# A change to a kernel

A Trainium2 kernel in Tile. Each change is traced through the code before it is run; then its result is given, and at the end why.

## The inputs

From the reference program:

~~~python
D_MODEL = 1024
BATCH = 1
SEQ = 512
DEPTH = 1
EPS = 1e-6
D_FF = 2816
FFN_RES_WEIGHT = 0.5
CONV_DIM = D_MODEL
CONV_K = 3
GLA_HEADS = 4
GLA_DK = D_MODEL // 2 // GLA_HEADS
GLA_DV = D_MODEL // GLA_HEADS
GLA_QK = GLA_HEADS * GLA_DK
GLA_V = GLA_HEADS * GLA_DV
GATE_RANK = 16
GATE_TAU = 16.0
CHUNK = 64
IN_SIZES = (CONV_DIM, CONV_DIM, CONV_DIM, GLA_QK, GLA_QK, GLA_V, GATE_RANK, GLA_V, D_MODEL, D_MODEL)
IN_COLS = sum(IN_SIZES)
SPLIT_POINTS = tuple(int(s) for s in np.cumsum(IN_SIZES)[:-1])
kernel_name = 'hybrid_conv_gla_macaron_block'
_drawn_inputs = setup_inputs
def setup_inputs(seed: int = 0) -> dict:
    key = jax.random.key(seed)
    ks = jax.random.split(key, 20)
    f32 = jnp.float32
    def nrm(k, shape, fan_in):
        return jax.random.normal(k, shape, f32) * (fan_in ** -0.5)
    def gain(k, shape):
        return 1.0 + 0.02 * jax.random.normal(k, shape, f32)
    L = DEPTH
    return {
        'x': jax.random.normal(ks[0], (BATCH, SEQ, D_MODEL), f32),
        'norm_ffn1_g': gain(ks[1], (L, D_MODEL)),
        'ffn1_w_gu': nrm(ks[2], (L, D_MODEL, 2 * D_FF), D_MODEL),
        'ffn1_w_down': nrm(ks[3], (L, D_FF, D_MODEL), D_FF),
        'norm_mix_g': gain(ks[4], (L, D_MODEL)),
        'w_in': nrm(ks[5], (L, D_MODEL, IN_COLS), D_MODEL),
        'conv_w': nrm(ks[6], (L, CONV_K, CONV_DIM), CONV_K),
        'gate_w_up': nrm(ks[7], (L, GATE_RANK, GLA_QK), GATE_RANK),
        'gate_b': 0.1 * jax.random.normal(ks[8], (L, GLA_QK), f32),
        'gla_norm_g': gain(ks[9], (L, GLA_V)),
        'w_out_conv': nrm(ks[10], (L, CONV_DIM, D_MODEL), CONV_DIM),
        'w_out_gla': nrm(ks[11], (L, GLA_V, D_MODEL), GLA_V),
        'w_o': nrm(ks[12], (L, D_MODEL, D_MODEL), D_MODEL),
        'norm_ffn2_g': gain(ks[13], (L, D_MODEL)),
        'ffn2_w_gu': nrm(ks[14], (L, D_MODEL, 2 * D_FF), D_MODEL),
        'ffn2_w_down': nrm(ks[15], (L, D_FF, D_MODEL), D_FF),
        'final_norm_g': gain(ks[16], (D_MODEL,)),
    }
def setup_inputs(seed=0):
    import zlib
    import numpy as np
    out = dict(_drawn_inputs(seed))
    spreads = {}
    factors = {'norm_ffn1_g': 4.843,
     'norm_mix_g': 2.903,
     'gate_b': 4.974,
     'gla_norm_g': 101.154,
     'norm_ffn2_g': 36.029,
     'final_norm_g': 23.427}
    for name, (base, spread) in spreads.items():
        noise = np.random.default_rng([zlib.crc32(name.encode()), seed]).standard_normal(out[name].shape)
        drawn = base * np.exp(spread * noise) if base else spread * noise
        out[name] = __import__('jax').numpy.asarray(drawn.astype(out[name].dtype))
    for name, factor in factors.items():
        out[name] = (out[name] * factor).astype(out[name].dtype)
    return out
~~~

## The kernel

This version passes the check below. Parts that the changes do not touch are left out, as marked.

~~~python
from contextlib import ExitStack
import concourse.bass as bass
import concourse.tile as tile
from concourse import mybir
from concourse.masks import make_identity
from concourse._compat import with_exitstack
F32 = mybir.dt.float32
F32R = mybir.dt.float32r
I32 = mybir.dt.int32
AF = mybir.ActivationFunctionType
ALU = mybir.AluOpType
ENG = mybir.EngineType
P = 128
S = 512
D = 1024
KD = D // P
DFF = 2816
KF = DFF // P
# ... lines 19 to 24 left out
NTB = S // P
EPS = 1e-6
TAU = 16.0
CB, CC, CU, QO, KO, VO = 0, 1024, 2048, 3072, 3584, 4096
# ... lines 29 to 34 left out
def k_parts(kt):
    return [(k0, min(8, kt - k0)) for k0 in range(0, kt, 8)]
def single(mat, kt, col):
    return [(mat, k0, nk, (col,), P) for k0, nk in k_parts(kt)]
def group(mat, kt, cols, slow=False):
    parts = [(0, 1), (1, 1)] if slow else [(0, 2)]
    parts += [(k0, 2) for k0 in range(2, kt, 2)]
    return [(mat, k0, nk, tuple(cols), P) for k0, nk in parts]
def full(mat, kt):
    return [(mat, k, 1, (0,), 1024) for k in range(kt)]
def unit_cols(u):
    return u[2] * len(u[3]) * u[4]
HW = 256
def order(firsts):
    seq = []
    n = len(firsts)
    for i, s in enumerate(firsts):
        if i == 0:
            seq += [(s, "m1"), (s, "p2")]
        seq += [(s, "q6"), (s, "p5"), (s, "q7")]
        if i + 1 < n:
            t = firsts[i + 1]
            seq += [(t, "m1"), (s, "p4")]
            seq += [(t, "p2"), (s, "p3")] if i + 2 < n else [(s, "p3")]
        else:
            seq += [(s, "p2"), (s, "p4"), (s, "p3")]
    return seq
PLAIN1, PLAIN2 = 4, 4
PLAN = []
STEPS = []
ENDS = []
def units(us):
    for u in us:
        STEPS.append((len(PLAN), None))
        PLAN.append(u)
def sets(mat, pairs):
    firsts = []
    for cols in pairs:
        firsts.append(len(PLAN))
        PLAN.extend((mat, 4 * j, 4, (c,), HW) for c in cols for j in range(2))
    STEPS.extend(order(firsts))
# ... lines 76 to 81 stand in the diff
        subs = []
        for u in range(2):
            subs.append(len(PLAN))
            PLAN.extend((mat, 8 * w + 4 * j + 2 * u, 2, (col + 512 * c,), 512)
                        for c in range(2) for j in range(2))
        for p in SEQ:
            STEPS.extend((n, p) for n in subs)
def ffn_plan(up, down, plain, slow):
    units(group(up, KD, (0, DFF, P, DFF + P), slow))
    for f in range(2, plain):
        units(single(up, KD, f * P))
        units(single(up, KD, DFF + f * P))
    sets(up, [(s * HW, DFF + s * HW) for s in range(plain // 2, KF // 2)])
    wide_sets(down, WIDE)
    units(full(down, KF)[8 * WIDE :])
    ENDS.append(len(STEPS))
def mixer_plan():
    units(group("w_in", KD, (QO, KO, QO + P, KO + P)))
    for h in (2, 3):
        units(single("w_in", KD, QO + h * P))
        units(single("w_in", KD, KO + h * P))
    wide_sets("w_in", 1, VO)
    base = {"ga": GA, "gb": GB, "cb": CB, "r": RO}
    sets("w_in", [(CC + i * HW, CU + i * HW) if n == "conv" else
                  (base[n] + 2 * i * HW, base[n] + (2 * i + 1) * HW) for n, i in MSETS])
    for d in range(KD):
        units(single("w_out_conv", KD, d * P))
    sets("w_out_gla", [(4 * i * P, (4 * i + 2) * P) for i in range(2)])
# ... lines 110 to 112 left out
    ENDS.append(len(STEPS))
# ... lines 114 to 119 left out
def block_kernel(ctx: ExitStack, tc: tile.TileContext, xT, vecs, gf, gup, wgl, wts, out):
# ... lines 121 to 125 left out
    cnt = [0]
    pools = {}
    def phase(odd, **bufs):
        stack = ExitStack()
        for n, b in bufs.items():
            pools[n] = stack.enter_context(
                tc.tile_pool(name=n if n != "small" else odd, bufs=b, reuse_waits="tile"))
        return stack
    def tile_of(pool, shape, dtype=F32):
        cnt[0] += 1
        return pools[pool].tile(shape, dtype, tag=pool, name=f"{pool}{cnt[0]}")
    def T(dtype=F32):
        return tile_of("tp", [P, S], dtype)
    def MM():
        cnt[0] += 1
        return ps.tile([P, S], F32, tag="mm", name=f"mm{cnt[0]}")
    def AUX():
        cnt[0] += 1
        return pa.tile([P, S], F32, tag="aux", name=f"aux{cnt[0]}")
    ones = front.tile([P, P], F32, tag="ones", name="ones")
    fill = front.tile([P, 24], F32, tag="fill", name="fill")
    nc.gpsimd.memset(fill, 0.0)
    nc.gpsimd.memset(ones, 1.0)
    warm = AUX()
    for i in range(WARM):
        nc.tensor.matmul(warm[:, :P], ones, ones, start=True, stop=True)
    warm_act = front.tile([P, 1], F32, tag="warm_act", name="warm_act")
    nc.scalar.activation(warm_act, ones[:, 0:1], AF.Silu)
    vec = front.tile([P, NVEC], F32, tag="vec", name="vec")
    nc.scalar.dma_start(vec, vecs)
    dram = ctx.enter_context(tc.tile_pool(name="dram", bufs=1, space=bass.MemoryType.DRAM))
    def big(name):
        return keep.tile([P, KD, S], F32, tag="X", name=name)
    XS = [big("X")]
    x = [XS[0][:, k] for k in range(KD)]
    for n, b in (("wh", 3), ("wl", 3), ("op", 14)):
        pools[n] = ctx.enter_context(tc.tile_pool(name=n, bufs=b))
    acc_row = ctx.enter_context(tc.tile_pool(name="acc_row", bufs=1))
    class Weights:
        def __init__(self, ahead):
            self.ahead = ahead
            self.issued = 0
            self.taken = 0
            self.end = 0
            self.ready = []
# ... lines 171 to 178 stand in the diff
                if p == "m1":
                    after = STEPS[i - 1][1] is not None and PLAN[STEPS[i - 1][0]][4] > HW
                    wait = PLAN[n][4] == HW and after
                    self.loads.setdefault(max(lo, i - (8 if wait else first)), []).append(n)
                    first = 6
                    self.sums.setdefault(max(lo + 3, i - 3), []).append(n)
            self.fetch(lo)
        def fetch(self, at):
# ... lines 187 to 213 stand in the diff
                raw = self.raw[n]
            else:
                a11, a12, a21, a22, s3 = self.raw[n]
                raw = {"m1": a11, "p2": a12, "q6": a11, "p5": a21, "q7": s3, "p4": a22,
                       "p3": a12}[p]
            late = at >= len(STEPS) - TAIL or ENDS[0] - TAIL <= at < ENDS[0] - 2
            h = tile_of("op" if late else "wh", [P, 1024], F32R)
            l = tile_of("op" if late else "wl", [P, 1024], F32R)
            self.cast = nc.scalar.copy(h[:, :w], raw[:, :w]).ins
# ... lines 223 to 229 stand in the diff
            self.ready.append((h, l))
        def take(self, unit=None):
            n, p = STEPS[self.taken]
            assert unit is None or PLAN[n] == unit, (PLAN[n], unit)
            while self.issued < self.end and self.issued <= self.taken + self.ahead:
                self.issue()
            self.taken += 1
            return self.ready.pop(0)
    W = Weights(2)
    ident = front.tile([P, P], F32, tag="ident", name="ident")
    make_identity(nc, ident)
    ones_r = front.tile([P, P], F32R, tag="ones_r", name="ones_r")
    nc.gpsimd.tensor_copy(ones_r, ones)
    def mm3(o, wh, wl, ah, al, first, last):
        nc.tensor.matmul(o, wh, ah, start=first, stop=False)
        nc.tensor.matmul(o, wh, al, start=False, stop=False)
        nc.tensor.matmul(o, wl, ah, start=False, stop=last)
    def mm_single(mat, kt, col, ah, al):
        o = MM()
        for u in single(mat, kt, col):
            h, l = W.take(u)
            for i in range(u[2]):
                k = u[1] + i
                mm3(o, h[:, i * P : (i + 1) * P], l[:, i * P : (i + 1) * P],
                    ah[k], al[k], k == 0, k == kt - 1)
        return o
    def mm_group(mat, kt, cols, ah, al, extra=None, slow=False):
        o = [MM() for _ in cols]
        n = len(cols)
        for u in group(mat, kt, cols, slow):
            h, l = W.take(u)
            for i in range(u[2]):
                k = u[1] + i
                for j, (w, a) in enumerate(((h, ah), (h, al), (l, ah))):
                    for c in range(n):
                        s = (i * n + c) * P
                        nc.tensor.matmul(o[c], w[:, s : s + P], a[k], start=k == 0 and j == 0,
                                         stop=k == kt - 1 and j == 2)
                if extra is not None:
                    extra(k)
        return o
    def split(v):
        h = T(F32R)
        l = T(F32R)
        nc.scalar.copy(h, v)
        nc.vector.tensor_tensor(out=l, in0=v, in1=h.bitcast(F32), op=ALU.subtract)
        return h, l
    def halves(dtype):
        t = tile_of("op", [P, 1024], dtype)
        return t[:, :S], t[:, S:]
    class Norm:
        def __init__(self, goff):
            self.goff = goff
            self.h, self.l = [], []
        def add(self, k, sooner=False):
            xh, xl = self.h, self.l
            if k == 0:
                self.acc = acc_row.tile([P, S], F32, tag="acc", name=f"acc{self.goff}")
            if k % 2 == 0:
                xh.extend(halves(F32R))
                xl.extend(halves(F32R))
            g = vec[:, self.goff + k : self.goff + k + 1]
            if sooner and k == 0:
                nc.vector.tensor_scalar(out=xh[k], in0=x[k], scalar1=g, scalar2=None,
                                        op0=ALU.mult)
            else:
                nc.scalar.activation(xh[k], x[k], AF.Copy, scale=g)
            nc.vector.scalar_tensor_tensor(
                out=xl[k], in0=x[k], scalar=g, in1=xh[k].bitcast(F32),
                op0=ALU.mult, op1=ALU.subtract,
            )
            if k == 0:
                nc.scalar.activation(self.acc, x[k], AF.Square)
            else:
                sq = T()
                nc.scalar.activation(sq, x[k], AF.Square)
                nc.vector.tensor_tensor(out=self.acc, in0=self.acc, in1=sq, op=ALU.add)
        def finish(self):
            return rstd_rows([self.acc], D)[0]
    def rstd_rows(accs, width):
        n = len(accs)
        cnt[0] += 1
        i = cnt[0]
        def small(tag):
            t = front.tile([P, HEADS * 16], F32, tag=tag, name=f"{tag}{i}")
            return t[:, : 16 * n]
        v, s, r, q = small("st_v"), small("st_s"), small("st_r"), small("st_q")
        for a, acc in enumerate(accs):
# ... lines 318 to 332 left out
                t.rearrange("p (b c) -> p b c", c=32),
                r[:, 16 * a : 16 * (a + 1)].unsqueeze(2).to_broadcast([P, 16, 32]))
            row = acc_row.tile([P, S], F32, tag="row", name=f"row{i}") if n == 1 else T()
            nc.vector.transpose(row, t)
            rows.append(row)
        return rows
    def newton_rsqrt(r, v, s, q):
        nc.scalar.activation(s, v, AF.Sqrt)
        nc.vector.reciprocal(s, s)
        nc.vector.tensor_tensor(out=q, in0=s, in1=s, op=ALU.mult)
        nc.vector.tensor_tensor(out=q, in0=q, in1=v, op=ALU.mult)
        nc.vector.tensor_scalar(out=q, in0=q, scalar1=-0.5, scalar2=1.5,
                                op0=ALU.mult, op1=ALU.add)
        nc.vector.tensor_tensor(out=r, in0=s, in1=q, op=ALU.mult)
    def mul(out_, a, b, eng=None):
        (eng or nc.vector).tensor_tensor(out=out_, in0=a, in1=b, op=ALU.mult)
    class Set:
        def __init__(self, group_, done):
            self.group = group_
            self.done = done
            self.bank = {}
            self.v = {}
        def run(self, p):
            b = {"m1": "b", "p2": "a", "q6": "b", "p5": "c", "q7": "b", "p4": "b", "p3": "c"}[p]
            fresh = b not in self.bank
            if fresh:
                self.bank[b] = MM()
            o = self.bank[b]
            bh, bl = self.group.get(p)
            h, l = W.take()
            for k in range(4):
                for e in range(2):
                    s = slice(k * HW + e * P, k * HW + (e + 1) * P)
                    t = slice(k * HW, (k + 1) * HW)
                    to = o[:, e * HW : (e + 1) * HW]
                    for j, (ww, aa) in enumerate(((h, bh), (h, bl), (l, bh))):
                        nc.tensor.matmul(to, ww[:, s], aa[:, t],
                                         start=fresh and k == 0 and e == 0 and j == 0,
                                         stop=k == 3 and j == 2, skip_group_check=True)
            if p == "m1" and self.forked:
                self.bank["a"] = MM()
                nc.scalar.copy(self.bank["a"], o)
            elif p in ("m1", "q6", "q7"):
                v = T()
                nc.scalar.copy(v, o)
                self.v[p] = v
            self.done(self, p)
        def first(self):
            if self.forked:
                return self.bank["a"]
            t = T()
            nc.vector.tensor_tensor(out=t, in0=self.bank["a"], in1=self.v["m1"], op=ALU.add)
            return t
    class Operands:
        ORDER = ("m1", "p2", "p5", "q6", "q7", "p4", "p3")
        def __init__(self, b):
            self.b = b
            self.parts = {}
            self.sums = set()
        def sum(self, p):
            b = self.b
            v = b(*{"m1": (0, 0), "p2": (1, 0), "p5": (0, 0), "q6": (0, 0), "q7": (0, 1),
                    "p4": (1, 0), "p3": (1, 1)}[p])
            if p not in self.sums:
                self.sums.add(p)
                if p == "p5":
# ... lines 399 to 402 left out
                if p == "q7":
                    nc.vector.tensor_tensor(out=v, in0=b(1, 1), in1=v, op=ALU.subtract)
                if p == "p4":
# ... lines 406 to 408 left out
        def make(self, p):
            if p in self.parts:
                return
            i = self.ORDER.index(p)
# ... lines 413 to 415 left out
            h, l = (tile_of("op", [P, 1024], F32R) for _ in range(2))
            hv, lv = (t.rearrange("p (k t) -> p k t", t=HW) for t in (h, l))
# ... lines 418 to 422 left out
    class DownOperands:
# ... lines 424 to 432 left out
        def make(self, p):
            if p in self.parts:
                return
            b = self.b
            if p == "q6":
                self.minus(b(1, 1), b(0, 1))
            if p == "q7":
                self.minus(b(0, 1), b(0, 0))
            if p == "p4":
                self.minus(b(0, 1), b(1, 0))
            v = b(*{"m1": (0, 0), "p5": (0, 1), "q6": (0, 1), "p2": (1, 0), "q7": (0, 0),
                    "p3": (1, 1), "p4": (1, 0)}[p])
            h, l = (tile_of("op", [P, 1024], F32R) for _ in range(2))
            hv, lv = (t.rearrange("p (k t) -> p k t", t=HW) for t in (h, l))
            nc.scalar.copy(hv, v)
            nc.vector.tensor_tensor(out=lv, in0=v, in1=hv.bitcast(F32), op=ALU.subtract)
            self.parts[p] = (h, l)
        def get(self, p):
            return self.parts[p]
    def natural_set(ops, banks, done, ahead=1):
        used = {"a"}
        for at, p in enumerate(SEQ):
            for q in SEQ[at : at + ahead + 1]:
                ops.make(q)
            n = {"m1": "b", "p2": "a", "q6": "b", "p5": "c", "q7": "b", "p4": "b", "p3": "c"}[p]
            fresh = n not in used
            used.add(n)
            o = banks[n]
            bh, bl = ops.get(p)
            for u in range(2):
                h, l = W.take()
                for i in range(2):
                    k = 2 * u + i
                    wh, wl = (a[:, i * 512 : (i + 1) * 512] for a in (h, l))
                    for t in range(2):
                        s = slice(k * HW + t * P, k * HW + (t + 1) * P)
                        nc.tensor.matmul(o[t], bh[:, s], wh, start=fresh and k == 0,
                                         stop=False, skip_group_check=True)
                        nc.tensor.matmul(o[t], bh[:, s], wl, start=False, stop=False,
                                         skip_group_check=True)
                        nc.tensor.matmul(o[t], bl[:, s], wh, start=False, stop=k == 3,
                                         skip_group_check=True)
            done(p, o)
    def run_sets(make, ahead=2, hooks={}):
        at = W.taken
        seq = []
        while STEPS[at + len(seq)][1] is not None and PLAN[STEPS[at + len(seq)][0]][4] == HW:
            seq.append(STEPS[at + len(seq)])
        sets = {n: None for n, _ in seq}
        number = {n: i for i, n in enumerate(sets)}
        for n, i in number.items():
            sets[n] = make(i)
            sets[n].forked = i > 0
        for i, (n, p) in enumerate(seq):
            for n_, p_ in seq[i : i + ahead + 1]:
                sets[n_].group.make(p_)
            sets[n].run(p)
            for f in hooks.get((number[n], p), ()):
                f()
    def ffn(up, down, norm, nxt, plain, at):
        xh, xl = norm.h, norm.l
        rows = []
        def finish(k):
            if k == at:
                rows.append(norm.finish())
        o = mm_group(up, KD, (0, DFF, P, DFF + P), xh, xl, extra=finish, slow=nxt is not None)
        row = rows[0]
        xn, xn_tile = {}, []
        def normed(j, l):
            if (j, l) not in xn:
                t = slice(l * HW, (l + 1) * HW)
                if not xn:
                    xn_tile.append(tile_of("hidw", [P, 4, 4, HW]))
# ... lines 506 to 515 left out
        hid = []
        wides = []
        def new_hid():
            i = len(hid)
            if i < 4 * WIDE:
                if i % 4 == 0:
                    wides.append(tile_of("hidw", [P, 8, S]))
                hid.append(wides[-1][:, 2 * (i % 4) : 2 * (i % 4) + 2])
            else:
                hid.append(tile_of("hid", [P, 2, S]))
            return hid[-1]
        def plain_pair(f, g, u):
# ... lines 528 to 533 left out
            mul(hid[-1][:, f % 2], s, t)
        xo.make("m1")
        plain_pair(0, o[0], o[1])
        xo.make("p2")
        plain_pair(1, o[2], o[3])
        for f in range(2, plain):
            g = mm_single(up, KD, f * P, xh, xl)
            u = mm_single(up, KD, DFF + f * P, xh, xl)
            if f == 2:
                xo.make("p5")
# ... lines 544 to 547 left out
        def down_operands(w):
            return DownOperands(
                lambda j, l: wides[w][:, 4 * j : 4 * j + 4, l * HW : (l + 1) * HW])
        def up_set(i):
            h = new_hid()
            def done(s, p):
                bank, v = s.bank, s.v
                if p == "p2":
                    s.g1 = T()
                    nc.scalar.activation(s.g1, s.first(), AF.Silu)
                if p == "q7":
                    u2 = T()
                    nc.vector.scalar_tensor_tensor(out=u2, in0=bank["c"], scalar=-1.0, in1=v["q7"],
                                                   op0=ALU.mult, op1=ALU.subtract)
                    s.u2 = u2
                if p == "p4":
                    nc.vector.scalar_tensor_tensor(
                        out=h[:, :, :HW], in0=pair(bank["b"]), scalar=-1.0, in1=pair(s.g1),
                        op0=ALU.mult, op1=ALU.mult)
                if p == "p3":
# ... lines 568 to 570 left out
                    mul(h[:, :, HW:], pair(s.u2), pair(g2))
                    if nxt is None and i < KD:
# ... lines 573 to 578 left out
        def pair(t):
            return t.rearrange("p (e t) -> p e t", t=HW)
        run_sets(up_set)
        def split_hid(k):
            h, l = (tile_of("op", [P, 2, S], F32R) for _ in range(2))
            t = hid[k // 2]
# ... lines 585 to 587 left out
        down_product(full(down, KF), split_hid, downs, nxt)
    def natural(i):
        X = XS[-1]
        o = AUX()
        for t in range(NTB):
            nc.tensor.transpose(o[:, t * P : (t + 1) * P], X[:, i, t * P : (t + 1) * P], ident)
        nc.scalar.copy(X[:, i], o)
    def down_product(us, split_hid, downs, nxt):
        X = XS[-1]
        def block(c, l):
            return X[:, 4 * c : 4 * c + 4, l * HW : (l + 1) * HW].rearrange(
# ... lines 599 to 601 left out
        S_ = {}
        def add(c, l, t, bank, scale):
            at = 2 * l + t, c
            if nxt is not None and at not in S_:
                S_[at] = T()
                nc.scalar.activation(S_[at], bank, AF.Copy, scale=2 * scale)
                return
            if nxt is not None:
                nc.vector.scalar_tensor_tensor(out=S_[at], in0=bank, scalar=2 * scale,
                                               in1=S_[at], op0=ALU.mult, op1=ALU.add)
                return
            x_ = block(c, l)[:, t]
            nc.vector.scalar_tensor_tensor(out=x_, in0=grid(bank), scalar=scale, in1=x_,
                                           op0=ALU.mult, op1=ALU.add)
        A = [MM(), MM()]
        def run_wide(w):
            banks = {"a": A, "b": [(MM, AUX)[w % 2]() for _ in range(2)], "c": [MM(), MM()]}
            def done(p, o):
                for t in range(2):
                    if p == "m1" and w == 0:
                        nc.scalar.copy(A[t], o[t])
                    elif p == "m1":
                        add(0, 0, t, o[t], 0.5)
                    elif p == "q6":
                        add(0, 1, t, o[t], 0.5)
                    elif p in ("p5", "q7"):
                        add(1, 1, t, o[t], -0.5)
                    elif p == "p4":
                        add(1, 0, t, o[t], -0.5)
                    elif p == "p3" and w < WIDE - 1:
                        add(0, 1, t, o[t], 0.5)
            natural_set(downs[w], banks, done)
            return banks["c"]
        for w in range(WIDE):
            C = run_wide(w)
        gr = []
        for e in range(0 if nxt else 2):
            g = acc_row.tile([P, S], F32, tag=("acc", "row")[e], name=f"gr{e}")
            nc.sync.dma_start(g, gf[:, 512 * e : 512 * (e + 1)].to_broadcast([P, 512]))
            gr.append(g)
        o = [[A[0], MM()], [A[1], MM()], [C[0], AUX()], [C[1], AUX()]]
        def mm(t, e, k, w, hl):
            wh, wl = (a[:, 512 * e : 512 * (e + 1)] for a in w)
            a, b = (v[:, k % 2, t * P : (t + 1) * P] for v in hl)
            nc.tensor.matmul(o[t][e], a, wh, start=k == K0 and e == 1, stop=False,
                             skip_group_check=True)
            nc.tensor.matmul(o[t][e], a, wl, start=False, stop=False, skip_group_check=True)
            nc.tensor.matmul(o[t][e], b, wh, start=False, stop=k == KF - 1,
                             skip_group_check=True)
        K0 = 8 * WIDE
        for k in range(K0, KF - TAIL):
            if k % 2 == 0:
                hl = split_hid(k)
            w = W.take(us[k])
            for t in range(NTB):
                for e in range(2):
                    mm(t, e, k, w, hl)
        w = [W.take(u) for u in us[KF - TAIL :]]
        hl = [split_hid(k) for k in range(KF - TAIL, KF, 2)]
        if nxt is not None:
            def back(i):
                o_ = MM()
                for t in range(NTB):
                    nc.tensor.transpose(o_[:, t * P : (t + 1) * P],
                                        S_[t, i // 4][:, i % 4 * P : (i % 4 + 1) * P], ident)
                nc.vector.scalar_tensor_tensor(out=x[i], in0=o_, scalar=0.5, in1=x[i],
                                               op0=ALU.mult, op1=ALU.add)
                nxt.add(i)
            for e in range(2):
                for t in range(NTB):
                    for i in range(TAIL):
                        mm(t, e, KF - TAIL + i, w[i], hl[i // 2])
                    if e == 1 and t % 2 == 0:
                        turned = halves(F32)
                    to = turned[t % 2] if e else S_[t, e]
                    nc.vector.tensor_tensor(out=to, in0=o[t][e], in1=S_[t, e], op=ALU.add)
                    S_[t, e] = to
                    if e == 1:
                        back(t)
            nxt.late = [lambda i=i: back(i) for i in range(NTB, KD)]
            return
        fin = []
        ys = [[] for _ in range(NTB)]
        def blocks(t):
            return t.rearrange("p (d i) -> p d i", i=P)
        last = NTB - 1
        def part(t, e, acc):
            for i in range(TAIL):
                mm(t, e, KF - TAIL + i, w[i], hl[i // 2])
# ... lines 691 to 710 left out
        def store(t):
# ... lines 712 to 716 left out
            (nc.scalar if t == last else nc.sync).dma_start(out[t, 1], ys[t][1])
        with tc.manual_schedule(engines={ENG.PE, ENG.DVE, ENG.Activation}):
            early = front.tile([P, 1], F32, tag="early", name="early")
            nc.scalar.activation(early, hl[-1][1][:, 1, 0:1].bitcast(F32), AF.Square)
            nc.scalar.activation(early, early, AF.Sqrt)
            for t in range(NTB):
# ... lines 723 to 732 left out
            store(last)
    def mixer(norm, nxt):
        xh, xl = norm.h, norm.l
        cpool = pools["small"]
        xs = dram.tile([KD, P, S], F32, tag="xs", name="xs")
        gates_d = {n: dram.tile([KD, P, S], F32, tag=n, name=n) for n in ("ga", "gb")}
        for k in range(NTB):
            nc.gpsimd.dma_start(xs[k], x[k])
        Y = [tile_of("y", [P, 2, S + 2]) for _ in range(4)]
# ... lines 742 to 745 left out
        QK = [two(0), two(1)] + [tile_of("qk", [P, 2, S]) for _ in range(2)]
        V0 = [two(2), two(3)]
        vt = [[V0[t // 2][:, t % 2] for t in range(NTB)],
              [tile_of("v", [P, S]) for _ in range(NTB)]]
        def G_tile(i, dtype=F32):
            cnt[0] += 1
            return pools["g"].tile([P, S], dtype, tag=f"g{i}", name=f"g{i}_{cnt[0]}")
        sc = pools["g"].tile([P, S], F32, tag="sc", name="sc")
        reset = pools["g"].tile([P, S], F32, tag="reset", name="reset")
        gup_w = pools["g"].tile([P, S], F32R, tag="gup_w", name="gup_w")
        glr = pools["g"].tile([P, S], F32R, tag="glr", name="glr")
# ... lines 757 to 788 left out
        def gate_k(k):
            if k < NTB:
                norm.late[k]()
                nc.gpsimd.dma_start(xs[NTB + k], x[NTB + k])
# ... lines 793 to 797 left out
        qk = mm_group("w_in", KD, (QO, KO, QO + P, KO + P), xh, xl, extra=gate_k)
# ... lines 799 to 809 left out
        for h in range(2):
            evac_q(h, qk[2 * h])
            evac_k(h, qk[2 * h + 1])
        X = XS[-1]
        done_k = set()
        def normed(j, l):
# ... lines 816 to 821 left out
            return X[:, 4 * j : 4 * j + 4, l * HW : (l + 1) * HW]
# ... lines 823 to 832 left out
        d2s = cpool.tile([P, NTB], F32, tag="d2", name="d2")
# ... lines 834 to 861 left out
        def bc(t):
            return t.unsqueeze(2).to_broadcast([P, NTB, CH])
# ... lines 864 to 875 left out
        def scores(h):
            q_, k_ = QK[h][:, 0], QK[h][:, 1]
            st = AUX()
            for t in range(NTB):
                b = slice(t * P, (t + 1) * P)
# ... lines 881 to 883 left out
            nc.vector.copy_predicated(
                sc.rearrange("p (b i) -> p b i", i=P),
                mask.unsqueeze(1).to_broadcast([P, NTB, P]),
                st.rearrange("p (b i) -> p b i", i=P),
            )
            n = NTB - 1
            tr = AUX()
            for t in range(n):
                b = slice(t * P, (t + 1) * P)
                nc.tensor.transpose(tr[:, b], KS[:, b], ident)
            nc.scalar.copy(E[:, : n * P], tr[:, : n * P])
        def state(h):
            v = vt[h // 2]
            for t in range(NTB - 1):
                if t % 2 == 0:
                    kv = AUX()
                hc = slice((t % 2) * DV, (t % 2) * DV + DV)
# ... lines 901 to 909 left out
        def output(h):
            v = vt[h // 2]
            for e in range(2):
                o = AUX()
                vc = (h % 2) * DV + e * P
                for t in range(NTB):
                    b = slice(t * P, (t + 1) * P)
# ... lines 917 to 936 left out
        def v_done(p, o):
            for t in range(2):
                if p == "m1":
                    nc.scalar.copy(A[t], o[t])
                elif p == "p2":
                    nc.scalar.copy(vt[0][t], o[t])
                elif p == "p5":
# ... lines 944 to 946 left out
                elif p == "q7":
# ... lines 948 to 950 left out
                elif p == "p3":
# ... lines 952 to 955 left out
            if p == "m1":
                scores(0)
        steps = [lambda: gates(0), decays, lambda: scale(0)]
        for h in range(2, HEADS):
            for c, evac in ((QO, evac_q), (KO, evac_k)):
# ... lines 961 to 963 left out
                if c == QO:
                    xo.make("p2" if h == 3 else "m1")
                elif h == 2:
                    xo.sum("p5")
# ... lines 968 to 976 left out
        chain = [(0, "q6", state, 0), (0, "q7", output, 0), (0, "p3", squares, 0),
                 (1, "q6", gates, 1), (1, "q7", None, 1), (1, "p4", scale, 1),
                 (2, "q6", scores, 1), (2, "q7", state, 1), (2, "p4", output, 1),
                 (3, "q6", squares, 1), (3, "q7", gates, 2), (3, "p3", None, 2),
                 (4, "q6", scale, 2), (4, "p3", scores, 2), (5, "q6", state, 2),
                 (5, "p4", output, 2), (5, "p3", squares, 2), (6, "q6", gates, 3),
                 (6, "q7", None, 3), (6, "p4", scale, 3), (7, "q6", scores, 3),
                 (7, "q7", state, 3), (7, "p4", output, 3), (8, "q6", squares, 3)]
        for n, p, f, h in chain:
            hooks[n, p] = [(lambda f=f, h=h: f(h)) if f else decays]
        hooks[2, "p3"] = [pads]
        def pair(t):
            return t.rearrange("p (e t) -> p e t", t=HW)
        def half(l):
            return slice(l * HW, (l + 1) * HW)
# ... lines 992 to 1007 left out
        def conv_done(i):
            def done(s, p):
                bank, v = s.bank, s.v
                u = Y[i][:, :, 2:]
                if p == "p2":
                    s.t1 = s.first()
# ... lines 1014 to 1016 left out
                if p == "q7":
                    s.u2 = T()
                    nc.vector.scalar_tensor_tensor(out=s.u2, in0=bank["c"], scalar=-1.0,
                                                   in1=v["q7"], op0=ALU.mult, op1=ALU.subtract)
                if p == "p4":
# ... lines 1022 to 1024 left out
                if p == "p3":
# ... lines 1026 to 1030 left out
        def cb_done(i):
            def done(s, p):
                bank, v = s.bank, s.v
                y = [Y[2 * i + a][:, :, 2:] for a in range(2)]
                if p == "p4":
# ... lines 1036 to 1040 left out
                if t is not None:
                    c = y[p == "q7"][:, :, half(p != "p2")]
                    mul(c, pair(t), c)
            return done
        def quarter(s, p):
            bank, v = s.bank, s.v
            if p not in ("p2", "q7", "p3"):
                return None
            if p == "p2":
                return s.first()
            t = T()
            if p == "q7":
                nc.vector.scalar_tensor_tensor(out=t, in0=bank["c"], scalar=-1.0, in1=v["q7"],
# ... lines 1054 to 1057 left out
        def act_done(func, use):
            def done(s, p):
                if p == "p4":
                    t = T()
                    nc.scalar.activation(t, s.bank["b"], func or AF.Copy, scale=-1.0)
                else:
                    t = quarter(s, p)
                    if t is None:
                        return
                    if p == "p2" and s.forked:
# ... lines 1068 to 1070 left out
                    elif func is not None:
                        nc.scalar.activation(t, t, func)
                use(int(p in ("p4", "q7")), int(p in ("q7", "p3")), t)
# ... lines 1074 to 1089 left out
        def make(n):
            name, i = MSETS[n]
            f = kinds[name](i)
            def done(s, p):
                if p in ("p2", "p5", "q7", "p4", "p3"):
# ... lines 1095 to 1099 left out
        def split_pair(v):
            h, l = (tile_of("op", [P, 2, S], F32R) for _ in range(2))
# ... lines 1102 to 1104 left out
        def parts(v):
            r = [hl for i in v for hl in split_pair(i)]
            return [a for a, _ in r], [b for _, b in r]
        def gate(name, d, l=None, t=None):
            t = T() if t is None else t
            if l is None:
# ... lines 1111 to 1115 left out
        def sigmoid(t):
            with tc.issue_after(W.cast):
# ... lines 1118 to 1126 left out
        AT = {3: "m1", 4: "p2", 6: "p5"}
        gb = {}
        ga = [gate("ga", d) for d in range(2)]
        x_old = [QK[2 + i][:, j] for i in range(2) for j in range(2)] + [
            pools["g"].tile([P, S], F32, tag=t, name=f"{t}_x") for t in ("sc", "reset", "gup_w", "glr")]
# ... lines 1132 to 1162 left out
        def gla_done(i):
            def done(s, p):
                if not (i == 1 and p in ("q6", "p5", "q7")):
                    finish_late()
                if p not in ("p2", "q7", "p4", "p3"):
                    return
                a, l = int(p in ("p4", "q7")), int(p in ("q7", "p3"))
                d = 4 * i + 2 * a
                g = gb[i, a, l]
                if p == "p4":
                    nc.vector.scalar_tensor_tensor(out=g, in0=s.bank["b"], scalar=-1.0, in1=g,
                                                   op0=ALU.mult, op1=ALU.mult)
                else:
                    mul(g, quarter(s, p), g)
                y = two(d // 2)
                nc.vector.tensor_tensor(out=y[:, :, half(l)], in0=y[:, :, half(l)], in1=pair(g),
                                        op=ALU.add)
                if p in ("p4", "p3"):
                    def f():
                        for j, (b, c) in enumerate(split_pair(y)):
                            m_h[d + j], m_l[d + j] = b, c
                    late.append(f)
            return done
        def reload():
            XS.append(big("X2"))
            x[:] = [XS[-1][:, k] for k in range(KD)]
        run_sets(lambda i: Set(oo, gla_done(i)), hooks={(0, "p3"): [reload]})
        finish_late()
        def evac(d, o):
            nc.vector.tensor_tensor(out=x[d], in0=o, in1=x_old[d], op=ALU.add)
            nxt.add(d)
        for d, o in enumerate(mm_group("w_o", KD, (0, P, 2 * P, 3 * P), m_h, m_l)):
            evac(d, o)
        for d in range(4, KD - 2):
# ... lines 1197 to 1203 stand in the diff
        for k in range(KD):
            nc.sync.dma_start(x[k], xT[k])
            if k < 2 or k == 3:
                W.issue()
        W.early = 5
        for k in range(KD):
# ... lines 1210 to 1216 stand in the diff
    with phase("small3", **FFN):
        W.phase(5)
        ffn("ffn2_w_gu", "ffn2_w_down", n2, None, PLAIN2, 5)
def kernel(**inputs):
    import numpy as _np
    import concourse.bacc as _bacc
    import concourse.tile as _tile
    from concourse import mybir as _mybir
    from concourse.bass_utils import run_bass_kernel_spmd as _run
    def cols(a):
        a = _np.asarray(a).reshape(-1, P)
        return a.T
    def block(u):
        mat, k0, nk, cs, w = u
        a = mats[mat]
        b = _np.stack([a[k0 * P : (k0 + nk) * P, c : c + w].reshape(nk, P, w) for c in cs], axis=1)
        return b.transpose(2, 0, 1, 3).reshape(-1)
    i = {n: _np.asarray(a) for n, a in inputs.items()}
    mats = {n: i[n][0] for n in ("ffn1_w_gu", "ffn1_w_down", "w_in", "w_out_conv", "w_out_gla",
                                 "w_o", "ffn2_w_gu", "ffn2_w_down")}
    arrays = {
        "xT": _np.ascontiguousarray(i["x"][0].T.reshape(KD, P, S)),
        "vecs": _np.ascontiguousarray(_np.concatenate(
            [cols(i[n]) for n in ("norm_ffn1_g", "norm_mix_g", "norm_ffn2_g",
                                  "gla_norm_g", "conv_w", "gate_b")], axis=1)),
        "gf": _np.ascontiguousarray(i["final_norm_g"].reshape(1, D)),
        "gup": _np.ascontiguousarray(i["gate_w_up"][0]),
# ... lines 1244 to 1250 left out
    args.append(nc.dram_tensor("y", (NTB, 2, P, 512), _mybir.dt.float32, kind="ExternalOutput").ap())
# ... lines 1252 to 1256 left out
~~~

## The check

Each version is built for the chip and then run in the instruction-level simulator with its race detector on. The run must end, and the outputs must be finite and agree with the reference within bounds. A version can fail by a data race, a semaphore race, a deadlock, NaN or inf, wrong values, a read of memory that it has not written, or a refusal by the build. The simulator fills memory that was never written with NaN and refuses most reads of bytes that still belong to an earlier tile. Tile gives a tile its slot at its first write; tiles of one tag take their slots in the order in which the code first writes them, while other ready work may be reordered; a deadlock over slots is found when the kernel is built. The race detector takes semaphore waits and drains, with what follows from them, as order. Queue order serves between TensorE's matmuls and transposes, except in the row-tile case below; on another engine it does not order a compute instruction's write after an earlier compute instruction's read, whatever the distance. It also counts as data races, when nothing orders them, two engines on one PSUM bank and 32-partition quadrant, reads included; two matmuls from different row tiles of one tiling mode into one bank and quadrant; and two Pool instructions in which different Q7 cores both read or both write the same 16 partitions, the cores being counted from each operand's start partition. A wait on an engine's compute instruction covers its earlier compute instructions. Most reads of SBUF or PSUM bytes last written under another tensor's name are refused, padding included.

## Change 1, to the kernel above

~~~diff
--- before.py
+++ after.py
@@ -76,6 +76,7 @@
 MSETS = [("ga", 0), ("gb", 0), ("ga", 1), ("conv", 0), ("gb", 1), ("conv", 1), ("conv", 2),
          ("conv", 3), ("cb", 0), ("cb", 1), ("r", 0), ("r", 1)]
 WIDE = 2
+SLOTS = 10
 SEQ = ("m1", "p5", "q6", "p2", "q7", "p3", "p4")
 def wide_sets(mat, n=1, col=0):
     for w in range(n):
@@ -171,8 +172,10 @@
             self.raw = {}
             self.loads = {}
             self.sums = {}
+            self.first = {}
         def phase(self, early, first=6):
             self.early = early
+            self.until = [-1] * SLOTS
             lo, self.end = self.end, [e for e in ENDS if e > self.end][0]
             for i in range(lo, self.end):
                 n, p = STEPS[i]
@@ -187,27 +190,41 @@
             inside = at < self.end and STEPS[at][1] is not None
             for n, p in STEPS[at : min(at + (3 if inside else self.early), self.end)]:
                 if p is None and n not in self.raw:
-                    self.raw[n] = self.dma(n)
+                    self.raw[n] = self.dma(n, STEPS.index((n, None)))
                 elif p is not None and not inside:
                     break
-        def dma(self, n):
+        def slot(self, until):
+            i = min(range(SLOTS), key=lambda j: self.until[j])
+            self.until[i] = until
+            cnt[0] += 1
+            return pools["f"].tile([P, 1024], F32, tag=f"f{i}", name=f"f{cnt[0]}")
+        def dma(self, n, until):
             u = PLAN[n]
             w = unit_cols(u)
             o = offset(n)
-            t = tile_of("f", [P, 1024])
+            t = self.slot(until)
             nc.sync.dma_start(t[:, :w], wts[o : o + P * w].rearrange("(p n) -> p n", p=P))
             return t
-        def add(self, out_, a):
-            nc.gpsimd.dma_start(out_, a, accum_op=ALU.add)
+        def load_set(self, n):
+            a = {p: STEPS.index((n, p)) for p in SEQ}
+            a21 = self.dma(n + 2, max(a["p5"], a["m1"] + 3))
+            a11 = self.dma(n, a["p2"] + 3)
+            a22 = self.dma(n + 3, a["p4"])
+            s3 = self.slot(a["q7"])
+            a12 = self.dma(n + 1, a["p3"])
+            self.raw[n] = [a11, a12, a21, a22, s3]
+        def add(self, out_, a, after=None):
+            with ExitStack() if after is None else tc.issue_after(after):
+                return nc.gpsimd.dma_start(out_, a, accum_op=ALU.add).ins
         def issue(self):
             at = self.issued
             self.fetch(at)
             for n in self.loads.get(at, ()):
-                self.raw[n] = [self.dma(n + i) for i in range(4)] + [tile_of("f", [P, 1024])]
+                self.load_set(n)
             for n in self.sums.get(at, ()):
                 a11, a12, a21, a22, s3 = self.raw[n]
                 nc.vector.tensor_tensor(out=s3, in0=a11, in1=a21, op=ALU.add)
-                self.add(a21, a22)
+                self.first[n] = self.add(a21, a22)
             n, p = STEPS[at]
             w = unit_cols(PLAN[n])
             if p is None:
@@ -223,7 +240,8 @@
             nc.vector.tensor_tensor(out=l[:, :w], in0=raw[:, :w], in1=h[:, :w].bitcast(F32),
                                     op=ALU.subtract)
             if p == "m1":
-                self.add(a11, a21)
+                twin = n + 4 if STEPS[at + 1] == (n + 4, "m1") else n
+                self.add(a11, a21, self.first[twin])
             if p == "p2":
                 self.add(a12, a11)
             self.issued += 1
@@ -1197,7 +1215,7 @@
             evac(d, mm_single("w_o", KD, d * P, m_h, m_l))
         for d, o in [(d, mm_single("w_o", KD, d * P, m_h, m_l)) for d in range(KD - 2, KD)]:
             evac(d, o)
-    FFN = dict(f=10, hidw=2, hid=3, tp=9)
+    FFN = dict(f=1, hidw=2, hid=3, tp=9)
     with phase("small1", **FFN):
         W.phase(1)
         n1 = Norm(V_G1)
@@ -1210,7 +1228,7 @@
             n1.add(k, sooner=True)
         nm = Norm(V_GM)
         ffn("ffn1_w_gu", "ffn1_w_down", n1, nm, PLAIN1, 5)
-    with phase("small2", f=10, tp=6, v=4, qk=2, g=1, y=4, small=1):
+    with phase("small2", f=1, tp=6, v=4, qk=2, g=1, y=4, small=1):
         W.phase(4, 5)
         n2 = Norm(V_G2)
         mixer(nm, n2)
~~~

### Trace

1. Hunks in order.
- H1: constant `SLOTS = 10`.
- H2: dict `self.first`; `self.until = [-1] * SLOTS`, reset in each `phase`.
- H3: `fetch` passes `STEPS.index((n, None))` to `dma`; new `slot(until)` picks tag `f{i}` in pool `f`; `load_set` allocates a21, a11, a22, s3, a12 in that order; `add` gains `after` and returns `.ins`; the first accumulate is stored in `self.first[n]`.
- H4: at `m1`, `add(a11, a21)` is issued after `self.first[twin]`, on the GpSimd queue.
- H5, H6: pool `f` goes from 10 bufs of one tag to 10 tags of 1 buf.
No PSUM bank or shape is touched.

2. Space. Before: 10 × 1024 × 4 B = 40 KiB per partition. After: ten tags × one buf × 4 KiB = 40 KiB. Equal.

3. Data mapping. Before, `raw[n]` = dma(n), dma(n+1), dma(n+2), dma(n+3), s3, unpacked as a11, a12, a21, a22, s3. After: a11 = dma(n), a12 = dma(n+1), a21 = dma(n+2), a22 = dma(n+3), stored as `[a11, a12, a21, a22, s3]`. Same bytes in the same roles. `a[p]` exists for all seven p: `order` emits m1, p2, q6, p5, q7, p4, p3 per set, and `wide_sets` emits all of SEQ.

4. What a one-buf tag demands. A new tile on `f{i}` gets the slot only after every accessor of the previous tile of that tag. If the old tile is read in code traced after the new tile's first write, the new write is delayed; that hangs only when the old tile's reader needs something behind the delayed write. So each reuse is tested: old tile's last reader against new tile's first reader.

5. Last accessors. a21: cast at p5, and read by `add(a11, a21)` at m1. a11: cast at m1 and q6, read by `add(a12, a11)` at p2. a12: cast at p2 and p3. a22: p4. s3: q7. Is `until` for a11, `a["p2"] + 3`, short of q6? First set: p2 = 1, q6 = 2, until 4. Middle sets: p2 at b-2, q6 at b, until b+1. Last set and SEQ put q6 before p2. All covered.

6. First FFN, plain part. `group` with slow gives 5 units (steps 0-4), four singles are steps 5-8, each with until equal to its step, on f0..f8; f9 stays -1. Nine sets follow, from step 9.

7. `order` for nine sets, absolute steps. s0: m1 9, p2 10, q6 11, p5 12, q7 13, p4 15, p3 17. s1: m1 14, p2 16, q6 18, p5 19, q7 20, p4 22, p3 24. s2: m1 21, and so on by 7. Loads: s0 at 9 − `first` (6) = 3, s1 at 8, s2 at 15; sums at m1 − 3.

8. s0 load at issue 3. The `early` window decides which plain units are already fetched (lines 1204-1209 and the order around `W.early = 5` are partly left out). With early 5, units 3-7 are fetched, and s0 takes f8, f9 (−1), then the slots with until 0, 1, 2, all cast. Unit 8, fetched at issue 4, takes until 3. With a smaller early there are more free slots.

9. s1 load at issue 8. Untils: s0 holds a21 12, a11 13, a22 15, s3 13, a12 17; plain slots hold 4, 5, 6, 7, 8. s1 takes a21→4, a11→5, a22→6, s3→7, a12→8. Unit 8 is cast at step 8 itself, and a12 is first read at 16. No cycle.

10. s2 load at issue 15. It takes s0's slots in order 12, 13, 13, 15, 17. a21, a11, a22 land on finished tiles. s3 takes a22(s0), cast at 15; s3 is first written at sums 18. a12(s2) takes a12(s0), last cast at step 17; its DMA is traced at 15 and waits. Does step 17 need anything behind that DMA on the SP queue? Step 17 reads a12(s0) after `add(a12, a11)` of step 10; steps 15-17 read s0 and s1 tiles, loaded earlier. `load_set` issues a12 last, so nothing of this set sits behind it. The wait resolves at 17, before the read at p2 = 23. Middle sets repeat this with period 7.

11. Wide sets, relative to W = first wide m1. Steps alternate sub A, sub B = A+4: m1 0/1, p5 2/3, q6 4/5, p2 6/7, q7 8/9, p3 10/11, p4 12/13. A loads at −6, B at −5; sums at −3, −2. The tail of `order`: second last set t7 has p4 −8, p3 −7; last set t8 has m1 −9, q6 −6, p5 −5, q7 −4, p2 −3, p4 −2, p3 −1. A takes t7's five slots, all finished by −7. B takes t8's: a21→until −5, a11→q7 slot −4, a22→a22 slot −2, s3→a12 slot −1, a12→a11 slot 0.

12. Suspicion at B: s3(B) is first written by the VectorE add at sums −2, but its slot belongs to a12(t8), whose last readers are the ScalarE copy and the VectorE subtract of step −1, traced later. In a strict trace-order queue this would be a cycle on VectorE. Tile gives the slot at the first write and may reorder other ready work; the subtract of step −1 writes a `wl` tile, another tag, and does not depend on s3(B). It runs first, then s3(B). `add(a21, a22)` of B follows that read of a21 on GpSimd. The `manual_schedule` block covers only the final tail. The suspicion closes, resting on reordering.

13. Second wide pair, loads at 8 and 9. A untils: a21 3, a11 9, a22 12, s3 8, a12 10; B: 4, 10, 13, 9, 11. Sorted: 3, 4, 8, 9, 9 go to C; 10, 10, 11, 12, 13 go to D. D's s3 takes a22(A), last read at step 12; the sum at issue 12 is traced just before that cast, the same inversion as step 12, resolved the same way. D's a12 waits for step 13 and is needed at 21. D's loads on SP wait for casts 10 and 11, which need nothing new.

14. Following `full` units, and the HW set after a wide set (loaded 8 steps early): each takes the smallest until. Plain unit K0, fetched within the 3-step window at −2, takes an early-finished slot. In the mixer, the set loaded at wide step 6 takes untils −1, 4, 8, 9, 9 and is first needed at sums 11. Acyclic.

15. `self.first[twin]`. For twin = n the sum was issued at max(lo+3, m1−3). In every phase m1 lies at least 8 steps past lo, so it exists. For A, `STEPS[at + 1] == (n + 4, "m1")` and first[B] is set at −2, before issue 0. For B, the next step is (A, p5), so twin = B. `at + 1` is in range at any m1.

16. Does the new edge close a cycle? `add(a11A, a21A)` follows first[B], which needs s3(B)'s sum, a22(B) (after step −2's cast) and step −1's cast. Those need `add(a12, a11)` of t8, traced at −3, free of the edge. `wh`/`wl` writes stay in order: −2, −1, 0 come before q6(A) at 4, the first reader that needs the delayed add. No cycle.

17. Races and reads. The NoSync edge only adds order; Tile still tracks the accumulates against casts through the tiles. s3 is fully written by the VectorE add before q7; casts read `[:, :w]`, which the DMA wrote under that name, and set units have w = 1024.

18. Weighing. No fault is certain. The riskiest new access is the s3(B) write in step 12, whose slot is released by later-traced VectorE work; it is closed by the scheduler's reordering and by `load_set` placing late-needed tiles on the late slots. A slot deadlock at build remains the only plausible failure. The forecast is a pass.

Verdict before the run: it passes the check (chance of passing: 72 in 100).

### Result

The version deadlocked.

~~~text
DeadlockException: Deadlock detected!
Tile f551_3662 (needed by I-3663, InstDMACopy from kernel.py::206) is waiting for a slot of tag 'f7' of pool 'f' (bufs=1); all of that tag's slots are held by f533_3586.
Tile f609_4040 (needed by I-4041, InstDMACopy from kernel.py::206) is waiting for a slot of tag 'f8' of pool 'f' (bufs=1); all of that tag's slots are held by f534_3588.
Tile f607_4037 (needed by I-4038, InstDMACopy from kernel.py::206) is waiting for a slot of tag 'f0' of pool 'f' (bufs=1); all of that tag's slots are held by f536_3592.
Tile f630_4178 (needed by I-4179, InstDMACopy from kernel.py::206) is waiting for a slot of tag 'f1' of pool 'f' (bufs=1); all of that tag's slots are held by f537_3593.
Tile f606_4035 (needed by I-4036, InstDMACopy from kernel.py::206) is waiting for a slot of tag 'f2' of pool 'f' (bufs=1); all of that tag's slots are held by f538_3595.
Tile f631_4180 (needed by I-4181, InstDMACopy from kernel.py::206) is waiting for a slot of tag 'f3' of pool 'f' (bufs=1); all of that tag's slots are held by f539_3597.
Tile sc_x_7293 (needed by I-7511, InstDMACopy from kernel.py::1173) is waiting for a slot of tag 'sc' of pool 'g' (bufs=1); all of that tag's slots are held by sc_3475.
Tile reset_x_7294 (needed by I-7556, InstDMACopy from kernel.py::1173) is waiting for a slot of tag 'reset' of pool 'g' (bufs=1); all of that tag's slots are held by reset_3476.
Tile gup_w_x_7295 (needed by I-7596, InstDMACopy from kernel.py::1173) is waiting for a slot of tag 'gup_w' of pool 'g' (bufs=1); all of that tag's slots are held by gup_w_3477.
Tile f634_4185 (needed by I-4186, InstDMACopy from kernel.py::206) is waiting for a slot of tag 'f4' of pool 'f' (bufs=1); all of that tag's slots are held by f540_3599.
Tile f632_4182 (needed by I-4183, InstDMACopy from kernel.py::206) is waiting for a slot of tag 'f6' of pool 'f' (bufs=1); all of that tag's slots are held by f542_3602.
[cut]
~~~

## Trying a fix

The message says f551 waits for `f7`, held by f533; the other lines, printed before the cut, follow. In the mixer, steps count from `lo`. `W.phase(4, 5)` gives a four-step window, so issue 3 has fetched units 0 to 6 into `f0` to `f6`. `loads` puts both V subsets there: 8 - 5 and 9 - 6. `load_set` takes `f7`, `f8`, `f9`, `f0`, `f1`, then `f2` to `f6`. Unit 7, fetched at issue 4, finds only untils of 11 or more, so `t = self.slot(until)` picks `f7`, f533's a21, last cast at step 10. That cast follows unit 7's through the `wh`/`wl` tiles: a cycle. A repair must give unit 7 its slot before the sets. The window does that without moving loads; both FFN phases already leave an expired slot.

~~~diff
--- before.py
+++ after.py
@@ -1230,5 +1230,5 @@
         ffn("ffn1_w_gu", "ffn1_w_down", n1, nm, PLAIN1, 5)
     with phase("small2", f=1, tp=6, v=4, qk=2, g=1, y=4, small=1):
-        W.phase(4, 5)
+        W.phase(5, 5)
         n2 = Norm(V_G2)
         mixer(nm, n2)
~~~

With five steps ahead, issue 3 fetches unit 7 into `f7` before the loads. The sets then take `f8`, `f9`, `f0`, `f1`, `f2` and `f3` to `f7`, with untils -1, -1 and 0 to 7. The later mixer sets and `w_out_conv` units find expired slots too. Space stays 40 KiB. The risk is s3 of the second subset on `f6`, traced before unit 6's cast, and a12 waiting for cast 7; both need reordering, or nothing behind them. Left-out lines keep some doubt; a pass is likelier. Chance of passing: 82 in 100.

The patched version passed the check.

The run confirms that a fifth step of window in the mixer cures the fault; the patched version was not run on a chip. Every part of the change stays. The try's "must give unit 7 its slot before the sets" is too strong: by the same count, loading the second V subset at issue 4 instead of 3 would leave unit 7 the slot of unit 2, already cast. The wider window holds for the whole mixer. The forecast's "later mixer sets" that "find expired slots too" is false: at issue 14 the set takes untils 11, 12, 16, 17 and 17, three not yet expired.

## Why change 1 failed

The check's rule decides: tiles of one tag are first written in code order, and a one-buffer tag is free only after its holder's last use. The cast of step 10 writes `wh` and `wl` tiles that come after those of step 7, and step 7 needs the waiting load. Before the change, one tag shared all ten buffers, and both `s3` tiles took slots only at issues 5 and 6, leaving room for unit 7.

On a chip. The build stops while the instructions are being ordered, so no program exists and nothing reaches a chip.

The trace in hindsight. No step visited the start of the mixer. Steps 6-10 ran only the first FFN, where only one set loads before the last plain unit is fetched. Step 14 took up the mixer only at "the set loaded at wide step 6" and closed with "Acyclic", without asking which slot the last plain unit before the wide pair finds. The opening of `mixer_plan`, `W.phase(4, 5)` and `first = 6` are all printed, and the test of step 4, applied there, shows the fault.

The counts in steps 7, 9, 11 and 13 hold on recount. Step 6's "on f0..f8; f9 stays -1" is false: only units 0-7 take f0-f7, the first set takes f8 and f9 at issue 3, and unit 8 goes to f3. Step 8's remark that lines 1204-1209 and the order around `W.early = 5` are partly left out is false: they are printed, and issue 3 of the first FFN runs with a window of five. Step 18's "No fault is certain" is false. The `s3(B)` inversion of step 12, named as the riskiest access, is not touched by the patch, and the patched version passed.

To carry over. When a shared pool tag is replaced by hand-picked one-buffer tags, run the slot choice by hand for every phase with its own prefetch arguments. At each allocation, check that the previous holder's last reader does not depend on the step that needs the new tile, above all where prefetched loads take every slot ahead of a unit that is needed sooner.
